# A change to a kernel

A Trainium2 kernel in raw Bass. Each change is traced through the code before it is run; then its result is given, and at the end why.

## The inputs

From the reference program:

~~~python
D_MODEL = 1024
BATCH = 1
SEQ = 512
DEPTH = 1
DEC_BATCH = 1
DEC_SEQ = 2048
PAST_LEN = 128
GRID_W = 64
GLA_HEADS = 4
GLA_DK = 64
GLA_DV = 128
GLA_LOWRANK = 16
GLA_TAU = 16.0
GLA_CHUNK = 64
NA_HEADS = 8
NA_DH = 64
NA_WIN_R = 8
NA_WIN_C = 16
NA_QBLOCK_C = 16
NA_BAND_C = 32
MIX_W = GLA_HEADS * GLA_DV + NA_HEADS * NA_DH
D_FF = 2816
CONV_W = 3
LN_EPS = 1e-5
RMS_EPS = 1e-6
DEEPNORM_ALPHA = (2.0 * DEPTH) ** 0.25
DEEPNORM_BETA = (8.0 * DEPTH) ** -0.25
IN_SIZES = (GLA_HEADS * GLA_DK, GLA_HEADS * GLA_DK, GLA_HEADS * GLA_DV, GLA_HEADS * GLA_DV,
            2 * GLA_LOWRANK, NA_HEADS * NA_DH, NA_HEADS * NA_DH, NA_HEADS * NA_DH)
IN_W = sum(IN_SIZES)
kernel_name = 'hymba_gla_natten_deepnorm_encoder'
_drawn_inputs = setup_inputs
def setup_inputs(seed: int = 0) -> dict:
    key = jax.random.key(seed)
    ks = jax.random.split(key, 24)
    nrm = lambda k, shape, scale: jax.random.normal(k, shape, jnp.float32) * scale
    gain = lambda k, shape: 1.0 + 0.02 * jax.random.normal(k, shape, jnp.float32)
    return {
        'x_prompt': nrm(ks[0], (BATCH, SEQ, D_MODEL), 1.0),
        'x_sample': nrm(ks[1], (DEC_BATCH, DEC_SEQ, D_MODEL), 1.0),
        'ln_in_g': gain(ks[2], (D_MODEL,)),
        'ln_in_b': nrm(ks[3], (D_MODEL,), 0.02),
        'w_in': nrm(ks[4], (DEPTH, D_MODEL, IN_W), D_MODEL ** -0.5),
        'gla_gate_w_fwd': nrm(ks[5], (DEPTH, GLA_LOWRANK, GLA_HEADS * GLA_DK), GLA_LOWRANK ** -0.5),
        'gla_gate_b_fwd': nrm(ks[6], (DEPTH, GLA_HEADS * GLA_DK), 0.1),
        'gla_gate_w_bwd': nrm(ks[7], (DEPTH, GLA_LOWRANK, GLA_HEADS * GLA_DK), GLA_LOWRANK ** -0.5),
        'gla_gate_b_bwd': nrm(ks[8], (DEPTH, GLA_HEADS * GLA_DK), 0.1),
        'gla_norm_g': gain(ks[9], (DEPTH, GLA_DV)),
        'na_rpb': nrm(ks[10], (DEPTH, NA_HEADS, 2 * NA_WIN_R - 1, 2 * NA_WIN_C - 1), 0.1),
        'w_out': nrm(ks[11], (DEPTH, MIX_W, D_MODEL), DEEPNORM_BETA * MIX_W ** -0.5),
        'ln1_g': gain(ks[12], (DEPTH, D_MODEL)),
        'ln1_b': nrm(ks[13], (DEPTH, D_MODEL), 0.02),
        'w_up': nrm(ks[14], (DEPTH, D_MODEL, 2 * D_FF), D_MODEL ** -0.5),
        'conv_w': nrm(ks[15], (DEPTH, CONV_W, 2 * D_FF), CONV_W ** -0.5),
        'conv_b': nrm(ks[16], (DEPTH, 2 * D_FF), 0.02),
        'w_down': nrm(ks[17], (DEPTH, D_FF, D_MODEL), DEEPNORM_BETA * D_FF ** -0.5),
        'ln2_g': gain(ks[18], (DEPTH, D_MODEL)),
        'ln2_b': nrm(ks[19], (DEPTH, D_MODEL), 0.02),
    }
def setup_inputs(seed=0):
    import zlib
    import numpy as np
    out = dict(_drawn_inputs(seed))
    spreads = {}
    factors = {'gla_gate_w_fwd': 3.559,
     'gla_gate_b_fwd': 8.0,
     'gla_gate_w_bwd': 3.74,
     'gla_gate_b_bwd': 8.0,
     'gla_norm_g': 8.0,
     'na_rpb': 8.0,
     'ln1_g': 2.77,
     'conv_b': 6.759,
     'ln2_g': 8.43,
     'ln2_b': 8.253,
     'ln1_b': 6.307}
    for name, (base, spread) in spreads.items():
        noise = np.random.default_rng([zlib.crc32(name.encode()), seed]).standard_normal(out[name].shape)
        drawn = base * np.exp(spread * noise) if base else spread * noise
        out[name] = __import__('jax').numpy.asarray(drawn.astype(out[name].dtype))
    for name, factor in factors.items():
        out[name] = (out[name] * factor).astype(out[name].dtype)
    return out
~~~

## The kernel

This version passes the check below. Parts that the changes do not touch are left out, as marked.

~~~python
from contextlib import ExitStack
import concourse.bass as bass
from concourse import mybir
import numpy as np
ALU = mybir.AluOpType
ACT = mybir.ActivationFunctionType
F32 = mybir.dt.float32
F32R = mybir.dt.float32r
I32 = mybir.dt.int32
AX_X = mybir.AxisListType.X
P = 128
D = 1024
KC = D // P
T_PROMPT, T_SAMPLE = 512, 2048
TOK = T_PROMPT + T_SAMPLE
BLK = 512
NBLK = TOK // BLK
TPB = BLK // P
# ... lines 19 to 24 left out
FC = D_FF // P
LN_EPS, RMS_EPS = 1e-5, 1e-6
ALPHA = 2.0 ** 0.25
# ... lines 28 to 39 left out
def three_pass(pe, out, lhs, rhs, first, last, skip=False):
# ... lines 41 to 45 left out
    def __init__(self, nc, ctx, stage, cleared=False):
        self.nc, self.ctx, self.stage, self.cleared = nc, ctx, stage, cleared
        self.sems = []
    def sb(self, name, shape, dt=F32):
        return self.ctx.enter_context(self.nc.sbuf_tensor(f"{self.stage}_{name}", shape, dt))
    def ps(self, name, shape, dt=F32):
        return self.ctx.enter_context(self.nc.psum_tensor(f"{self.stage}_{name}", shape, dt))
    def sem(self, name):
        if self.cleared:
            return self.nc.alloc_semaphore(name=f"{self.stage}_{name}")
        self.sems.append(self.ctx.enter_context(self.nc.semaphore(f"{self.stage}_{name}")))
        return self.sems[-1]
# ... lines 58 to 74 left out
SEQS = ((0, T_PROMPT // CHUNK), (T_PROMPT // CHUNK, NCHUNK))
CPB = BLK // CHUNK
IN_AT = {0: [45, 53, 61, 69, 77], 1: [49, 57, 65, 73, 81], 2: [109, 113, 117, 121, 125], 3: [129, 133, 137, 141, 145]}
OUT_AT = {0: [96, 99, 102, 105, 108], 1: [112, 116, 120, 124, 128], 2: [144, 148, 152, 155, 158],
          3: [160, 163, 166, 169, 172]}
TAIL = 4
def project_gla(nc, x, ln_g, ln_b, w_pass, w_lr, w_gate, b_gate, norm_g, ident_in, causal_in,
                rpb_pad, xln, xt_s, qk_s, lr_s, kq_s, tok_v, tok_g, tok_nv, rpb_rep, mix_hi, mix_lo):
    ins = sorted(((h, b) for h in range(GLA_H) for b in range(NBLK)), key=lambda hb: IN_AT[hb[0]][hb[1]])
# ... lines 84 to 116 left out
    with nc.cleanup_on_exit(), ExitStack() as ctx:
        st = Store(nc, ctx, "front", cleared=True)
# ... lines 119 to 129 left out
        stats, agg = st.sb("stats", [P, TILES, 2, 6]), st.sb("agg", [P, TILES, 2])
        std, rstd = (st.sb(n, [P, TILES]) for n in ("std", "rstd"))
        eps, rms_eps = st.sb("eps", [P, 1]), st.sb("rms_eps", [P, 1])
# ... lines 133 to 152 left out
        acc = st.ps("acc", [P, UNITS, BLK])
        bank = st.ps("bank", [P, 4, BLK])
        ps_z, ps_k, ps_u = bank[:, 0, :], bank[:, 1, :], bank[:, 2:4, :]
        ps_f, ps_b, ps_o, ps_w = (bank[:, i, :] for i in range(4))
        consts_in, gains_in, consts_set = st.sem("consts_in"), st.sem("gains_in"), st.sem("consts_set")
# ... lines 158 to 402 left out
            def root(T):
                act.wait_ge(measured, 2 * (T + 1))
                act.activation(std[:, T % TILES:T % TILES + 1], agg[:, T % TILES, 1:2], ACT.Sqrt,
                               bias=eps[:, 0:1]).then_inc(rooted, 1)
            def split(m):
                act.wait_ge(w_in[m % RAWS], 16 * (m // RAWS + 1))
                w_place_free(act, m)
                act.activation(w[:, m % WRING, 0, :], raw[:, m % RAWS, :], ACT.Copy).then_inc(w_hi, 1)
# ... lines 411 to 419 left out
            def evict(n, u):
                blk = n // KC
                if u < UNITS - 1:
                    act.wait_ge(acc_done, blk * (UNITS - 1) + u + 1)
                else:
                    act.wait_ge(stepped, n + 1)
                need(act, out_stored[u], 16 * stored_by(blk))
                if blk in VG_BLOCKS:
                    act.activation(out[:, u, VG_W:], acc[:, u, VG_W:], ACT.Silu).then_inc(gated, 1)
                else:
                    act.activation(out[:, u, :], acc[:, u, :], ACT.Copy).then_inc(copied[u], 1)
# ... lines 431 to 533 left out
        def _(dve):
            def measure(T):
                s = T % TILES
                dve.wait_ge(x_in[s], 16 * (T // TILES + 1))
                for half in range(2):
                    ins_ = dve.bn_stats(stats[:, s, half, :], region[:, s, half * BLK:(half + 1) * BLK])
                ins_.then_inc(measured, 1)
                dve.wait_ge(measured, 2 * T + 1)
                dve.bn_aggr(agg[:, s, :], stats[:, s].rearrange("p h s -> p (h s)")).then_inc(measured, 1)
# ... lines 543 to 552 left out
            def split(m):
                dve.wait_ge(w_hi, m + 1)
                dve.tensor_tensor(w[:, m % WRING, 1, :], raw[:, m % RAWS, :], w[:, m % WRING, 0, :].bitcast(F32),
                                  ALU.subtract).then_inc(w_lo, 1)
# ... lines 557 to 564 left out
            def evict(n, u):
                blk = n // KC
                if blk in VG_BLOCKS:
                    dve.wait_ge(gated, VG_BLOCKS.index(blk) * UNITS + u + 1)
                else:
                    dve.wait_ge(acc_done, blk * (UNITS - 1) + u + 1)
                need(dve, out_stored[u], 16 * stored_by(blk))
                width = VG_W if blk in VG_BLOCKS else BLK
                dve.tensor_copy(out[:, u, 0:width], acc[:, u, 0:width]).then_inc(copied[u], 1)
# ... lines 574 to 656 left out
            for n in range(-1, STEPS):
# ... lines 658 to 668 left out
                if p == 0:
                    if n + TURN_AHEAD < PER_PASS:
                        slice_lo(n + TURN_AHEAD)
                    if b + 1 < NBLK and kc < TPB:
                        T = (b + 1) * TPB + kc
# ... lines 674 to 838 left out
ROWS_U = BLK // GRID_W
# ... lines 840 to 842 left out
BIAS_ROWS, BIAS_COLS = 16, 48
# ... lines 844 to 848 left out
TABLE_ROWS = 48
# ... lines 850 to 852 left out
PARTS = ((8, 4, 12, 4), (20, 0, 16, 12), (36, 0, 12, 16), (0, 4, 8, 20))
# ... lines 854 to 857 left out
N_WRING, N_XRING, N_AHEAD, N_S = 12, 8, 6, 4
# ... lines 859 to 870 left out
def natten(nc, xt_s, w_pair, tok_v, rpb_rep, col_mask, row_mask, ident_in, mix_hi, mix_lo):
# ... lines 872 to 878 left out
    with nc.cleanup_on_exit(), ExitStack() as ctx:
        st = Store(nc, ctx, "near", cleared=True)
        ident = st.sb("ident", [P, P])
        cmask, rmask = st.sb("cmask", [P, 3, BAND]), st.sb("rmask", [P, TABLE_ROWS])
        bias = st.sb("bias", [P, 2, BIAS_ROWS, BIAS_COLS])
        table = st.sb("table", [P, 2, 3, TABLE_ROWS, BAND])
# ... lines 885 to 895 left out
        acc = st.ps("acc", [P, 3, BLK])
# ... lines 897 to 899 left out
        consts_in, bias_in = st.sem("consts_in"), st.sem("bias_in")
# ... lines 901 to 1018 left out
            def split(m):
                act.wait_ge(w_in[m % RAWS], 16 * (m // RAWS + 1))
                w_place_free(act, m)
                act.activation(w[:, m % N_WRING, 0, 0:P], raw[:, m % RAWS, 0:P], ACT.Copy, scale=DH ** -0.5)
                act.activation(w[:, m % N_WRING, 0, P:], raw[:, m % RAWS, P:], ACT.Copy).then_inc(w_hi, 1)
            def evict(n):
                B, b = n // KC, where(n)[1]
                act.wait_ge(acc_done, B + 1)
                act.activation(q[:, 0, b, :].rearrange("p (b a c) -> p a b c", b=NQB, c=QB_C),
                               acc[:, (2 * B) % 3, :].rearrange("p (a b c) -> p a b c", b=NQB, c=QB_C), ACT.Copy).then_inc(qk_hi, 1)
                act.wait_ge(stepped, n + 1)
                act.activation(k[:, 0, b * BLK:(b + 1) * BLK], acc[:, (2 * B + 1) % 3, :], ACT.Copy).then_inc(qk_hi, 1)
# ... lines 1031 to 1061 left out
            def split(m):
                dve.wait_ge(w_hi, m + 1)
                hi = w[:, m % N_WRING, 0, :].bitcast(F32)
                dve.scalar_tensor_tensor(w[:, m % N_WRING, 1, 0:P], raw[:, m % RAWS, 0:P], DH ** -0.5, hi[:, 0:P],
                                         ALU.mult, ALU.subtract)
                dve.tensor_tensor(w[:, m % N_WRING, 1, P:], raw[:, m % RAWS, P:], hi[:, P:], ALU.subtract).then_inc(w_lo, 1)
            def evict(n):
                B, b = n // KC, where(n)[1]
                dve.wait_ge(qk_hi, 2 * B + 1)
                order = "p (b a c) -> p a b c"
                dve.tensor_tensor(q[:, 1, b, :].rearrange(order, b=NQB, c=QB_C),
                                  acc[:, (2 * B) % 3, :].rearrange("p (a b c) -> p a b c", b=NQB, c=QB_C),
                                  q[:, 0, b, :].bitcast(F32).rearrange(order, b=NQB, c=QB_C), ALU.subtract).then_inc(qk_lo, 1)
                dve.wait_ge(qk_hi, 2 * B + 2)
                dve.tensor_tensor(k[:, 1, b * BLK:(b + 1) * BLK], acc[:, (2 * B + 1) % 3, :],
                                  k[:, 0, b * BLK:(b + 1) * BLK].bitcast(F32), ALU.subtract).then_inc(qk_lo, 1)
# ... lines 1078 to 1125 left out
        def _(pe):
# ... lines 1127 to 1155 left out
            def turn(j):
                groups = UNITS_NA[jobs[j][1]][1]
                if j == 0:
                    pe.wait_ge(consts_in, 48)
                for side in range(2):
                    pe.wait_ge(p_done, 2 * j + side + 1)
                    need(pe, pt_dve if side else pt_act, j)
                    for g in range(groups):
                        mm = pe.transpose(ps_t[:, side, g * P:(g + 1) * P], s[:, j % N_S, side, g * P:(g + 1) * P], ident[:])
                    mm.then_inc(t_done, 1)
            def weigh_values(j):
# ... lines 1167 to 1177 left out
                for g in range(groups):
                    for side in range(2):
                        mm = pe.matmul(ps_o[half_of(side), cb * P:(cb + 1) * P], v[:, first + g, cb, half_of(side)],
# ... lines 1181 to 1191 left out
HALF = D // 2
EDGE = 2
NBANK = 4
NW = 4
NRAW = 2
NGK = KC
GK_AHEAD = 6
UNITS_UP = 2 * FC
# ... lines 1200 to 1205 stand in the diff
    for b in range(NBLK):
        table += [(UP, b, u) for u in range(UNITS_UP)]
        if b + 1 < NBLK:
            table += [(MIX, b + 1, j) for j in range(SLOTS_MIX)]
        table += [(DOWN, b, j) for j in range(SLOTS_DOWN)]
    return table
def trunk(nc, xln, mix_hi, mix_lo, w_out, w_up, w_down, wo_s, wu_s, wd_s, conv, ln1_g, ln1_b, ln2_g, ln2_b, ident_in,
          x1, y_all):
    table = slot_table()
    place = {key: n for n, key in enumerate(table)}
    fresh = [b == 0 for _, b, _ in table]
# ... lines 1217 to 1227 left out
    with ExitStack() as ctx:
        st = Store(nc, ctx, "trunk")
# ... lines 1230 to 1237 left out
        gain1, shift1 = st.sb("gain1", [P, D]), st.sb("shift1", [P, D])
        gain2, shift2 = st.sb("gain2", [P, D]), st.sb("shift2", [P, D])
        cw = st.sb("cw", [P, FC, 2, 4])
        ident = st.sb("ident", [P, P])
# ... lines 1242 to 1250 stand in the diff
        acc = raw[:].rearrange("p a (b n) -> p a b n", b=2)
        y_last = g[0:1, 0:2, :].rearrange("p a n -> p (a n)")
        ps_h = st.ps("ps_h", [P, NBANK, BLK])
        ps_f = st.ps("ps_f", [P, TPB, HALF])
        consts_in, consts_set = st.sem("consts_in"), st.sem("consts_set")
        raw_in = [st.sem(f"raw_in_{i}") for i in range(NRAW)]
        w_in = [st.sem(f"w_in_{i}") for i in range(NW)]
        w_stored = [st.sem(f"w_stored_{i}") for i in range(NW)]
        m_in = [st.sem(f"m_in_{kc}") for kc in range(KC)]
        w_used = st.sem("w_used")
        split_hi, split_lo = st.sem("split_hi"), st.sem("split_lo")
        h_out = st.sem("h_out")
        edge_set, edge_saved, conv_step = st.sem("edge_set"), st.sem("edge_saved"), st.sem("conv_step")
        silu_done, g_done = st.sem("silu_done"), st.sem("g_done")
        gk_hi, gk_lo, gk_used = st.sem("gk_hi"), st.sem("gk_lo"), st.sem("gk_used")
        f_done, added = st.sem("f_done"), st.sem("added")
# ... lines 1267 to 1273 stand in the diff
        last_step, last_silu, acc_step = st.sem("last_step"), st.sem("last_silu"), st.sem("acc_step")
# ... lines 1275 to 1281 stand in the diff
        def evicted(b, stage):
# ... lines 1283 to 1290 stand in the diff
            at = T_PROMPT - 1 + (b - 1) * BLK + t * P
            skip = int(b == 1 and t == 0)
            return slice(at + skip, at + P), skip
        def tok(b, t):
            return slice(b * BLK + t * P, b * BLK + (t + 1) * P)
        def ring_free(eng, n):
            if n >= NW:
# ... lines 1298 to 1303 stand in the diff
            if b == LAST and stage == DOWN and j >= NW:
                eng.wait_ge(acc_step, 4 * (j - NW + 1))
            if b == 1:
                first = place[stage, 0, j]
                eng.wait_ge(w_stored[first % NW], 16 * (store_no[first] + 1))
            src = (wo_s, wu_s, wd_s)[stage][j]
            eng.dma_start(w[:, n % NW].bitcast(F32), src).then_inc(w_in[n % NW], 16)
# ... lines 1311 to 1330 left out
        def _(sp):
# ... lines 1332 to 1344 left out
            for n, (stage, b, j) in enumerate(table):
                if fresh[n]:
# ... lines 1347 to 1349 left out
                    src = (w_out, w_up, w_down)[stage][j]
                    sp.dma_start(raw[:, fi % NRAW], src).then_inc(raw_in[fi % NRAW], 16)
# ... lines 1352 to 1355 left out
                    if n == 5:
                        sp.dma_start(gain1[:], ln1_g.partition_broadcast(P)).then_inc(consts_in, 16)
# ... lines 1358 to 1365 stand in the diff
                    if n % 2 == 0:
                        load_split(sp, n)
                if stage == UP and b < LAST and 10 <= j < 10 + KC:
                    load_m(b + 1, j - 10)
        @block.gpsimd
        def _(pool):
            def load_rows(b, stage, t):
# ... lines 1373 to 1379 left out
                else:
                    rows, skip = out_rows(b, t)
# ... lines 1382 to 1391 left out
            def store_x1(b, t):
                pool.wait_ge(ln1_step, (b * TPB + t + 1) * 3)
                pool.dma_start(x1[tok(b, t), :], y[:, t, :]).then_inc(x1_stored[t], 16)
            def finish(b, t):
                k = b * TPB + t
                pool.wait_ge(centred, k + 1)
                pool.tensor_tensor(y[:, t, :], y[:, t, :], gain2[:], ALU.mult).then_inc(gained, 1)
                pool.wait_ge(gained, 2 * k + 1)
                pool.tensor_tensor(y[:, t, :], y[:, t, :], shift2[:], ALU.add).then_inc(gained, 1)
# ... lines 1401 to 1411 stand in the diff
                        finish(b - 1, t)
                if b < LAST:
                    for t in range(TPB):
                        load_rows(b + 1, MIX, t)
                    for t in range(TPB):
                        store_x1(b + 1, t)
                for t in range(TPB):
# ... lines 1419 to 1431 stand in the diff
        @block.scalar
        def _(act):
            def split(n):
                fi = fresh_no[n]
                act.wait_ge(raw_in[fi % NRAW], 16 * (fi // NRAW + 1))
# ... lines 1437 to 1444 stand in the diff
            def turn_out(b, t):
# ... lines 1446 to 1452 stand in the diff
                i, at = c % 2, 1 if b == 0 else EDGE
                act.wait_ge(w_used, place[UP, b, u] + 1)
                need(act, g_done, b * FC + c - 1)
# ... lines 1456 to 1459 left out
                act.activation(tt[:, i, s, :], ps_h[:, u % NBANK, :], ACT.Identity, bias=tap[:, 3:4],
                               scale=tap[:, at:at + 1]).then_inc(h_out, 1)
# ... lines 1462 to 1464 left out
            def split_g(b, r):
                k = r % FC
                act.wait_ge(g_done, b * FC + k + 1)
                gk_free(act, b, r)
                act.activation(m[:, 0, r % NGK, :], g[:, k, :], ACT.Copy).then_inc(gk_hi, 1)
            act.wait_ge(consts_set, 5)
            split(0)
            split(1)
            for n, (stage, b, j) in enumerate(table):
                ahead(n)
# ... lines 1475 to 1486 stand in the diff
                of, steps = gk_steps(stage, b, j)
                for r in steps:
                    split_g(of, r)
                if stage == DOWN:
                    if j == 0:
                        if b < LAST:
                            root(b + 1, MIX)
                        else:
                            act.wait_ge(last_step, 4)
# ... lines 1496 to 1511 stand in the diff
                fi = fresh_no[n]
                dve.wait_ge(split_hi, fi + 1)
# ... lines 1514 to 1537 stand in the diff
                    ins = measure(b, stage, 1, t)
                ins.then_inc(stats_done, 1)
                dve.wait_ge(stats_done, k + 1)
                for t in range(TPB):
                    ins = dve.bn_aggr(agg[:, t, :], stats[:, t].rearrange("p h s -> p (h s)"))
                ins.then_inc(var_done, 1)
# ... lines 1544 to 1547 left out
            def inverse(b, stage):
                k = norms(b, stage)
                dve.wait_ge(std_done, k + 1)
                dve.reciprocal(rstd[:], std[:]).then_inc(rstd_done, 1)
            def centre(b, stage, t, sem):
                dve.wait_ge(rstd_done, norms(b, stage) + 1)
                dve.tensor_scalar(y[:, t, :], y[:, t, :], agg[:, t, 0:1], rstd[:, t:t + 1],
                                  ALU.subtract, ALU.mult).then_inc(sem, 1)
# ... lines 1556 to 1563 stand in the diff
                dve.tensor_tensor(y[:, t, :], y[:, t, :], shift1[:], ALU.add).then_inc(ln1_step, 1)
            def turn_out(b, t):
                for half in range(2):
# ... lines 1567 to 1573 stand in the diff
                if b:
                    e = ((b - 1) * FC + c) * 2 + s
                    need(dve, edge_saved, e + 1 - 2 * FC if b > 1 else 0)
                    need(dve, conv_step, (b * UNITS_UP + 2 * c + s - 4) * 2 + 2)
                    dve.tensor_copy(hb[:, c % 2, s, 0:EDGE], carry[:, c, s, :]).then_inc(edge_set, 1)
            def product(b, c):
                i = c % 2
                dve.wait_ge(silu_done, b * FC + c + 1)
# ... lines 1582 to 1627 left out
            def last_rows(j):
                n = place[DOWN, LAST, j]
                half, pair = divmod(j, SLOTS_DOWN // 2)
                dve.wait_ge(w_in[n % NW], 16 * load_no[n])
                for i in range(2):
                    for hl in range(2):
# ... lines 1634 to 1636 left out
                        dve.scalar_tensor_tensor(a, w[:, n % NW, hl, i * HALF:(i + 1) * HALF].bitcast(F32),
                                                 last_g[:, 2 * pair + i:2 * pair + i + 1], a,
                                                 ALU.mult, ALU.add).then_inc(acc_step, 1)
            dve.memset(eps[:], LN_EPS).then_inc(consts_set, 1)
            dve.memset(ones[:], 1.0).then_inc(consts_set, 1)
            dve.memset(carry[:], 0.0).then_inc(consts_set, 1)
            dve.memset(hb[:, :, :, 0:1], 0.0).then_inc(consts_set, 1)
            dve.memset(hb[:, :, :, BLK + 1:BLK + 2], 0.0).then_inc(consts_set, 1)
            dve.wait_ge(consts_set, 5)
            split(0)
# ... lines 1647 to 1659 stand in the diff
                        statistics(b - 1, DOWN)
                    if b and 4 <= j < 4 + TPB:
                        if j == 4:
                            inverse(b - 1, DOWN)
                        centre(b - 1, DOWN, j - 4, centred)
                    up(b, j)
                    if j == UNITS_UP - 1:
                        product(b, FC - 1)
# ... lines 1668 to 1681 stand in the diff
                    if b < LAST:
                        if j == 0:
                            inverse(b + 1, MIX)
# ... lines 1685 to 1690 left out
                            last_product()
                        last_rows(j)
                    if j == SLOTS_DOWN // 2 - 1:
# ... lines 1694 to 1731 stand in the diff
                if fresh[n]:
                    pe.wait_ge(split_lo, fresh_no[n] + 1)
# ... lines 1734 to 1748 stand in the diff
                if u == 0:
                    pe.wait_ge(xt_lo, (b + 1) * TPB * 2)
                if u >= NBANK:
                    pe.wait_ge(h_out, b * UNITS_UP + u - NBANK + 1)
                for kc in range(KC):
                    cols = slice(kc * P, (kc + 1) * P)
                    mm = three_pass(pe, ps_h[:, u % NBANK, :], (w[:, n % NW, 0, cols], w[:, n % NW, 1, cols]),
# ... lines 1756 to 1759 left out
            def add_to(n, t, i, lhs, first, last, ps=ps_f):
                cols, out = slice(t * P, (t + 1) * P), slice(i * HALF, (i + 1) * HALF)
                return three_pass(pe, ps[:, t, :], (lhs[0][:, cols], lhs[1][:, cols]),
                                  (w[:, n % NW, 0, out], w[:, n % NW, 1, out]), first, last)
            def mix(n, b, j):
                half, pair = divmod(j, SLOTS_MIX // 2)
# ... lines 1766 to 1769 left out
                for t, i in ([(t, i) for t in range(TPB) for i in range(2)] if closing else
# ... lines 1771 to 1774 left out
                    mm = add_to(n, t, i, (m[:, 0, k], m[:, 1, k]), k == 0, k == KC - 1, ps_h if half and b == 0 else ps_f)
# ... lines 1776 to 1778 left out
            def down(n, b, j):
                half, pair = divmod(j, SLOTS_DOWN // 2)
                closing = pair == SLOTS_DOWN // 2 - 1
                for t, i in ([(t, i) for t in range(TPB) for i in range(2)] if closing else
# ... lines 1783 to 1785 left out
                    if t == 0:
                        pe.wait_ge(gk_lo, b * 2 * FC + r + 1)
                    if k == 0:
                        bank_free(b, DOWN, half, t)
                    mm = add_to(n, t, i, (m[:, 0, r % NGK], m[:, 1, r % NGK]), k == 0, k == FC - 1)
                    if i == 0 and t == TPB - 1:
                        mm.then_inc(gk_used, 1)
# ... lines 1793 to 1818 stand in the diff
    xln, x1 = scratch("xln", TOK, D), scratch("x1", TOK, D)
    xt_s, qk_s = scratch("xt_s", NBLK, KC, P, 2, BLK), scratch("qk_s", GLA_H, P, TOK)
    lr_s, kq_s = scratch("lr_s", 4 * LOWRANK, TOK), scratch("kq_s", GLA_H, NBLK, P, 2, BLK)
# ... lines 1822 to 1839 left out
    half = GLA_H * DV // 2
# ... lines 1841 to 1877 left out
    y_all = nc.dram_tensor("y_all", (TOK, D), F32, kind="ExternalOutput").ap()
# ... lines 1879 to 1882 left out
~~~

## The check

Each version is built for the chip and then run in the instruction-level simulator with its race detector on. The run must end, and the outputs must be finite and agree with the reference within bounds. A version can fail by a data race, a semaphore race, a deadlock, NaN or inf, wrong values, a read of memory that it has not written, or a refusal by the build. The simulator fills memory that was never written with NaN and refuses most reads of bytes that still belong to an earlier tile. The race detector takes semaphore waits and drains, with what follows from them, as order. Queue order serves between TensorE's matmuls and transposes, except in the row-tile case below; on another engine it does not order a compute instruction's write after an earlier compute instruction's read, whatever the distance. It also counts as data races, when nothing orders them, two engines on one PSUM bank and 32-partition quadrant, reads included; two matmuls from different row tiles of one tiling mode into one bank and quadrant; and two Pool instructions in which different Q7 cores both read or both write the same 16 partitions, the cores being counted from each operand's start partition. A wait on an engine's compute instruction covers its earlier compute instructions. Most reads of SBUF or PSUM bytes last written under another tensor's name are refused, padding included.

## Change 1, to the kernel above

~~~diff
--- before.py
+++ after.py
@@ -1200,6 +1200,7 @@
 SLOTS_MIX = 2 * KC // 2
 SLOTS_DOWN = FC
 MIX, UP, DOWN = range(3)
+MIX_GROUP, DOWN_GROUP = NW, 3
 S0_TOK = T_PROMPT
 def slot_table():
     table = [(MIX, 0, half * (SLOTS_MIX // 2) + pair) for pair in range(SLOTS_MIX // 2) for half in range(2)]
@@ -1242,9 +1243,8 @@
         carry = st.sb("carry", [P, FC, 2, EDGE])
         stats, agg = st.sb("stats", [P, TPB, 2, 6]), st.sb("agg", [P, TPB, 2])
         std, rstd, eps = st.sb("std", [P, TPB]), st.sb("rstd", [P, TPB]), st.sb("eps", [P, 1])
-        offset = st.sb("offset", [P, TPB])
         stats_last, agg_last = st.sb("stats_last", [1, 2, 6]), st.sb("agg_last", [1, 2])
-        std_last, rstd_last, offset_last = (st.sb(f"{n}_last", [1, 1]) for n in ("std", "rstd", "offset"))
+        std_last, rstd_last = (st.sb(f"{n}_last", [1, 1]) for n in ("std", "rstd"))
         last_t = st.sb("last_t", [P, 2, 2, FC])
         last_g = st.sb("last_g", [P, FC])
         ones = st.sb("ones", [P, 1])
@@ -1267,7 +1267,9 @@
         y_in = [st.sem(f"y_in_{t}") for t in range(TPB)]
         stats_done, var_done, std_done, rstd_done = (st.sem(n) for n in ("stats_done", "var_done", "std_done", "rstd_done"))
         ln1_step, centred, gained = st.sem("ln1_step"), st.sem("centred"), st.sem("gained")
-        centre_set, end_gained = st.sem("centre_set"), st.sem("end_gained")
+        tile_done, tile_stats, tile_var = st.sem("tile_done"), st.sem("tile_stats"), st.sem("tile_var")
+        tile_std, tile_rstd, end_gained = st.sem("tile_std"), st.sem("tile_rstd"), st.sem("end_gained")
+        late_in = st.sem("late_in")
         x1_stored = [st.sem(f"x1_stored_{t}") for t in range(TPB)]
         y_stored = [st.sem(f"y_stored_{t}") for t in range(TPB)]
         tr_done, xt_hi, xt_lo = st.sem("tr_done"), st.sem("xt_hi"), st.sem("xt_lo")
@@ -1275,7 +1277,10 @@
         last_sum, last_in, last_out = st.sem("last_sum"), st.sem("last_in"), st.sem("last_out")
         block = ctx.enter_context(nc.Block())
         LAST = NBLK - 1
+        MIX_CLOSES, DOWN_CLOSES = SLOTS_MIX - MIX_GROUP, SLOTS_DOWN - DOWN_GROUP
         EVICTS = 2 * TPB
+        END_ORDER = (0, 1, TPB, 2, 3)
+        MIX_LAST = SLOTS_MIX - 1
         def need(eng, sem, value):
             if value > 0:
                 eng.wait_ge(sem, value)
@@ -1283,8 +1288,10 @@
             if stage == MIX:
                 return EVICTS * (2 * b - 1 if b else 0)
             return EVICTS * (2 * b + (2 if b < LAST else 1))
+        def rows_in(b, stage):
+            return evicted(b, stage) // EVICTS
         def norms(b, stage):
-            return evicted(b, stage) // EVICTS
+            return rows_in(b, stage) - 1
         def out_rows(b, t):
             if b == 0:
                 return slice(t * P, (t + 1) * P), 0
@@ -1298,6 +1305,10 @@
                 eng.wait_ge(w_used, n - NW + 1)
                 if fresh[n - NW]:
                     eng.wait_ge(w_stored[n % NW], 16 * (store_no[n - NW] + 1))
+        def turn_bank(b, t, half):
+            if b == 0:
+                return (ps_f, ps_h)[half][:, t, :]
+            return ps_h[:, 2 * (t % 2) + half, :]
         def load_split(eng, n):
             stage, b, j = table[n]
             ring_free(eng, n)
@@ -1358,8 +1369,9 @@
                         sp.dma_start(shift1[:], ln1_b.partition_broadcast(P)).then_inc(consts_in, 16)
                         sp.dma_start(ident[:], ident_in).then_inc(consts_in, 16)
                         sp.dma_start(cw[:], conv).then_inc(consts_in, 16)
-                        sp.dma_start(gain2[:], ln2_g.partition_broadcast(P)).then_inc(consts_in, 16)
-                        sp.dma_start(shift2[:], ln2_b.partition_broadcast(P)).then_inc(consts_in, 16)
+                    if n == SLOTS_MIX + 4:
+                        sp.dma_start(gain2[:], ln2_g.partition_broadcast(P)).then_inc(late_in, 16)
+                        sp.dma_start(shift2[:], ln2_b.partition_broadcast(P)).then_inc(late_in, 16)
                 else:
                     while unstored:
                         store_fresh(unstored.pop(0))
@@ -1401,11 +1413,12 @@
                 pool.wait_ge(gained, 2 * k + 2)
                 rows, skip = out_rows(b, t)
                 pool.dma_start(y_all[rows, :], y[skip:P, t, :]).then_inc(y_stored[t], 16)
+            pool.wait_ge(w_used, 1)
             for t in range(TPB):
                 load_rows(0, MIX, t)
-            pool.wait_ge(consts_in, 96)
             for t in range(TPB):
                 store_x1(0, t)
+            pool.wait_ge(late_in, 32)
             for b in range(NBLK):
                 if b:
                     for t in range(TPB):
@@ -1419,13 +1432,12 @@
                     load_rows(b, DOWN, t)
             pool.wait_ge(gk_lo, LAST * 2 * FC + FC + 2)
             pool.dma_start(y_last, x1[TOK - 1:TOK, :]).then_inc(last_in, 16)
-            finish(LAST, 0)
-            for i, t in enumerate(range(1, TPB)):
-                rows, skip = out_rows(LAST, t)
-                pool.wait_ge(end_gained, 2 * (i + 1))
-                pool.dma_start(y_all[rows, :], y[:, t, :]).then_inc(y_stored[t], 16)
-            pool.wait_ge(end_gained, 2 * TPB)
-            pool.dma_start(y_all[TOK - 1:TOK, :], y_last).then_inc(last_out, 16)
+            for i in END_ORDER:
+                pool.wait_ge(end_gained, 2 * (END_ORDER.index(i) + 1))
+                if i < TPB:
+                    pool.dma_start(y_all[out_rows(LAST, i)[0], :], y[:, i, :]).then_inc(y_stored[i], 16)
+                else:
+                    pool.dma_start(y_all[TOK - 1:TOK, :], y_last).then_inc(last_out, 16)
             for t in range(TPB):
                 pool.wait_ge(y_stored[t], 16 * NBLK)
             pool.wait_ge(last_out, 16)
@@ -1437,8 +1449,11 @@
                 ring_free(act, n)
                 act.activation(w[:, n % NW, 0], raw[:, fi % NRAW], ACT.Copy).then_inc(split_hi, 1)
             def ahead(n):
-                if n + 2 < len(table) and fresh[n + 2]:
+                if n + 2 < len(table) and fresh[n + 2] and n not in (MIX_LAST - 1, MIX_LAST):
                     split(n + 2)
+            def tile_root(i, std_of, agg_of, eps_of):
+                act.wait_ge(tile_var, i + 1)
+                act.activation(std_of, agg_of[:, 1:2], ACT.Sqrt, bias=eps_of).then_inc(tile_std, 1)
             def root(b, stage):
                 act.wait_ge(var_done, norms(b, stage) + 1)
                 act.activation(std[:], agg[:, :, 1], ACT.Sqrt, bias=eps[:, 0:1]).then_inc(std_done, 1)
@@ -1446,7 +1461,7 @@
                 for half in range(2):
                     act.wait_ge(tr_done, (b * TPB + t) * 2 + half + 1)
                     act.activation(xt[:, 0, half * 4:half * 4 + 4, t * P:(t + 1) * P],
-                                   ps_h[:, 2 * (t % 2) + half, :].rearrange("p (c n) -> p c n", n=P),
+                                   turn_bank(b, t, half).rearrange("p (c n) -> p c n", n=P),
                                    ACT.Copy).then_inc(xt_hi, 1)
             def up(b, u):
                 c, s = divmod(u, 2)
@@ -1475,12 +1490,19 @@
                 load = n + NW - 1
                 if load < len(table) and load % 2 and not fresh[load]:
                     load_split(act, load)
+                if n == MIX_LAST:
+                    for t in range(TPB):
+                        tile_root(t, std[:, t:t + 1], agg[:, t, :], eps[:, 0:1])
+                        if t == 2:
+                            turn_out(0, 0)
+                    turn_out(0, 1)
+                    split(MIX_LAST + 1)
+                    turn_out(0, 2)
+                    turn_out(0, 3)
+                    split(MIX_LAST + 2)
                 if stage == UP:
                     if b == 0 and j == 0:
-                        root(0, MIX)
-                        for t in range(TPB):
-                            turn_out(0, t)
-                        act.wait_ge(consts_in, 96)
+                        act.wait_ge(consts_in, 64)
                     if b and j == 3:
                         root(b - 1, DOWN)
                     up(b, j)
@@ -1496,16 +1518,11 @@
                             act.activation(last_t[:, 1, 0, :], last_t[:, 0, 0, :], ACT.Silu).then_inc(last_silu, 1)
                     if b < LAST and 2 <= j < 2 + TPB:
                         turn_out(b + 1, j - 2)
-            for t in range(TPB):
-                act.wait_ge(var_done, 2 * NBLK - 1 + t + 1)
-                act.activation(std[:, t:t + 1], agg[:, t, 1:2], ACT.Sqrt, bias=eps[:, 0:1]).then_inc(std_done, 1)
-                act.wait_ge(centre_set, t + 1)
-                act.activation(y[:, t, :], y[:, t, :], ACT.Identity, bias=offset[:, t:t + 1],
-                               scale=rstd[:, t:t + 1]).then_inc(centred, 1)
-            act.wait_ge(var_done, 2 * NBLK - 1 + TPB + 1)
-            act.activation(std_last[:], agg_last[:, 1:2], ACT.Sqrt, bias=eps[0:1, 0:1]).then_inc(std_done, 1)
-            act.wait_ge(centre_set, TPB + 1)
-            act.activation(y_last, y_last, ACT.Identity, bias=offset_last[:], scale=rstd_last[:]).then_inc(centred, 1)
+            for i in END_ORDER:
+                if i < TPB:
+                    tile_root(TPB + END_ORDER.index(i), std[:, i:i + 1], agg[:, i, :], eps[:, 0:1])
+                else:
+                    tile_root(TPB + END_ORDER.index(i), std_last[:], agg_last[:], eps[0:1, 0:1])
         @block.vector
         def _(dve):
             def split(n):
@@ -1514,24 +1531,51 @@
                 dve.tensor_tensor(w[:, n % NW, 1], raw[:, fi % NRAW], w[:, n % NW, 0].bitcast(F32),
                                   ALU.subtract).then_inc(split_lo, 1)
             def ahead(n):
-                if n + 2 < len(table) and fresh[n + 2]:
+                if n + 2 < len(table) and fresh[n + 2] and n not in (MIX_LAST - 1, MIX_LAST):
                     split(n + 2)
             def evict(b, stage, half, tiles=range(TPB)):
                 e = evicted(b, stage) + half * TPB
                 for t in tiles:
                     if half == 0:
-                        dve.wait_ge(y_in[t], 16 * (norms(b, stage) + 1))
+                        dve.wait_ge(y_in[t], 16 * (rows_in(b, stage) + 1))
                     if t < TPB - 1:
-                        dve.wait_ge(f_done, e // TPB * (TPB - 1) + t + 1)
+                        dve.wait_ge(f_done, (e // TPB - 2) * (TPB - 1) + t + 1)
                     else:
                         last = SLOTS_MIX if stage == MIX else SLOTS_DOWN
                         dve.wait_ge(w_used, place[stage, b, (half + 1) * last // 2 - 1] + 1)
-                    part = y[:, t, half * HALF:(half + 1) * HALF]
-                    src = ps_h if (b, stage, half) == (0, MIX, 1) else ps_f
-                    dve.scalar_tensor_tensor(part, part, ALPHA, src[:, t, :], ALU.mult, ALU.add).then_inc(added, 1)
+                    add_rows(t, half, ps_f)
+            def add_rows(t, half, src):
+                part = y[:, t, half * HALF:(half + 1) * HALF]
+                dve.scalar_tensor_tensor(part, part, ALPHA, src[:, t, :], ALU.mult, ALU.add).then_inc(added, 1)
             def measure(b, stage, half, t):
                 dve.wait_ge(added, evicted(b, stage) + half * TPB + t + 1)
                 return dve.bn_stats(stats[:, t, half, :], y[:, t, half * HALF:(half + 1) * HALF])
+            def tile_norm(i, rows, stats_of, agg_of, std_of, rstd_of, gain_of, shift_of, done, base):
+                dve.wait_ge(tile_stats, i + 1)
+                dve.bn_aggr(agg_of, stats_of).then_inc(tile_var, 1)
+                dve.wait_ge(tile_var, i + 1)
+                dve.scalar_tensor_tensor(rows, rows, agg_of[:, 0:1], gain_of, ALU.subtract, ALU.mult).then_inc(done, 1)
+                dve.wait_ge(tile_std, i + 1)
+                dve.reciprocal(rstd_of, std_of).then_inc(tile_rstd, 1)
+                dve.wait_ge(tile_rstd, i + 1)
+                dve.wait_ge(done, base + 1)
+                return dve.scalar_tensor_tensor(rows, rows, rstd_of, shift_of, ALU.mult, ALU.add)
+            def first_norm(t):
+                dve.wait_ge(y_in[t], 16)
+                if t < TPB - 1:
+                    dve.wait_ge(tile_done, t + 1)
+                else:
+                    dve.wait_ge(w_used, SLOTS_MIX)
+                for half, src in enumerate((ps_f, ps_h)):
+                    add_rows(t, half, src)
+                for half in range(2):
+                    dve.wait_ge(added, 2 * t + half + 1)
+                    ins = dve.bn_stats(stats[:, t, half, :], y[:, t, half * HALF:(half + 1) * HALF])
+                ins.then_inc(tile_stats, 1)
+                if t == 0:
+                    dve.wait_ge(consts_in, 64)
+                tile_norm(t, y[:, t, :], stats[:, t].rearrange("p h s -> p (h s)"), agg[:, t, :], std[:, t:t + 1],
+                          rstd[:, t:t + 1], gain1[:], shift1[:], ln1_step, 3 * t).then_inc(ln1_step, 2)
             def statistics(b, stage):
                 k = norms(b, stage)
                 for t in range(TPB):
@@ -1556,8 +1600,6 @@
             def norm1(b, t):
                 centre(b, MIX, t, ln1_step)
                 k = (b * TPB + t) * 3
-                if b == 0 and t == 0:
-                    dve.wait_ge(consts_in, 96)
                 dve.wait_ge(ln1_step, k + 1)
                 dve.tensor_tensor(y[:, t, :], y[:, t, :], gain1[:], ALU.mult).then_inc(ln1_step, 1)
                 dve.wait_ge(ln1_step, k + 2)
@@ -1567,7 +1609,7 @@
                     dve.wait_ge(xt_hi, (b * TPB + t) * 2 + half + 1)
                     at = (slice(None), slice(half * 4, half * 4 + 4), slice(t * P, (t + 1) * P))
                     dve.tensor_tensor(xt[:, 1, half * 4:half * 4 + 4, t * P:(t + 1) * P],
-                                      ps_h[:, 2 * (t % 2) + half, :].rearrange("p (c n) -> p c n", n=P),
+                                      turn_bank(b, t, half).rearrange("p (c n) -> p c n", n=P),
                                       xt[:, 0, half * 4:half * 4 + 4, t * P:(t + 1) * P].bitcast(F32),
                                       ALU.subtract).then_inc(xt_lo, 1)
             def edge_in(b, c, s):
@@ -1647,13 +1689,17 @@
             split(1)
             for n, (stage, b, j) in enumerate(table):
                 ahead(n)
+                if n == MIX_LAST:
+                    for t in range(TPB):
+                        first_norm(t)
+                        if t == 2:
+                            turn_out(0, 0)
+                    turn_out(0, 1)
+                    split(MIX_LAST + 1)
+                    turn_out(0, 2)
+                    turn_out(0, 3)
+                    split(MIX_LAST + 2)
                 if stage == UP:
-                    if b == 0 and j == 0:
-                        for t in range(TPB):
-                            norm1(0, t)
-                            if t:
-                                turn_out(0, t - 1)
-                        turn_out(0, TPB - 1)
                     if j == 0:
                         edge_in(b, 0, 0)
                     if b and j == 1:
@@ -1668,14 +1714,12 @@
                 of, steps = gk_steps(stage, b, j)
                 for r in steps:
                     split_g(of, r)
-                if stage == MIX:
+                if stage == MIX and b:
                     if j == SLOTS_MIX // 2 - 1:
                         first_half(b, MIX)
                     if j == SLOTS_MIX - 1:
                         evict(b, MIX, 1)
                         statistics(b, MIX)
-                        if b == 0:
-                            inverse(0, MIX)
                 if stage == DOWN:
                     if j == 0 and b == LAST:
                         last_token()
@@ -1694,38 +1738,31 @@
                         first_half(b, DOWN)
                     if j == SLOTS_DOWN - 1 and b < LAST:
                         evict(b, DOWN, 1)
-            end = 2 * NBLK - 1
-            def end_norm(i, agg_of, std_of, rstd_of, offset_of, stats_of):
-                dve.wait_ge(stats_done, end + i + 1)
-                dve.bn_aggr(agg_of, stats_of).then_inc(var_done, 1)
-                dve.wait_ge(std_done, end + i + 1)
-                dve.reciprocal(rstd_of, std_of).then_inc(rstd_done, 1)
-                dve.wait_ge(rstd_done, end + i + 1)
-                dve.tensor_scalar(offset_of, agg_of[:, 0:1], rstd_of, -1.0, ALU.mult, ALU.mult).then_inc(centre_set, 1)
-            for t in range(TPB):
-                evict(LAST, DOWN, 1, [t])
-                measure(LAST, DOWN, 1, t).then_inc(stats_done, 1)
-                end_norm(t, agg[:, t, :], std[:, t:t + 1], rstd[:, t:t + 1], offset[:, t:t + 1],
-                         stats[:, t].rearrange("p h s -> p (h s)"))
-            dve.wait_ge(last_in, 16)
-            dve.wait_ge(last_sum, 1)
-            for half in range(2):
-                part = y_last[:, half * HALF:(half + 1) * HALF]
-                dve.scalar_tensor_tensor(part, part, ALPHA, ps_h[0:1, half, :], ALU.mult, ALU.add).then_inc(added, 1)
-            dve.wait_ge(added, 2 * NBLK * EVICTS + 2)
-            for half in range(2):
-                ins = dve.bn_stats(stats_last[:, half, :], y_last[:, half * HALF:(half + 1) * HALF])
-            ins.then_inc(stats_done, 1)
-            end_norm(TPB, agg_last[:], std_last[:], rstd_last[:], offset_last[:],
-                     stats_last[:].rearrange("p h s -> p (h s)"))
-            def end_gain(i, rows, gain_of, shift_of, order):
-                dve.wait_ge(centred, order)
-                dve.tensor_tensor(rows, rows, gain_of, ALU.mult).then_inc(end_gained, 1)
-                dve.wait_ge(end_gained, 2 * i + 1)
-                dve.tensor_tensor(rows, rows, shift_of, ALU.add).then_inc(end_gained, 1)
-            for i, t in enumerate(range(1, TPB)):
-                end_gain(i, y[:, t, :], gain2[:], shift2[:], LAST * TPB + t + 1)
-            end_gain(TPB - 1, y_last, gain2[0:1, :], shift2[0:1, :], NBLK * TPB + 1)
+            base = evicted(LAST, DOWN) + TPB
+            dve.wait_ge(late_in, 32)
+            for k, i in enumerate(END_ORDER):
+                if i < TPB:
+                    if i < TPB - 1:
+                        dve.wait_ge(tile_done, TPB - 1 + i + 1)
+                    else:
+                        dve.wait_ge(w_used, len(table))
+                    add_rows(i, 1, ps_f)
+                    dve.wait_ge(added, base + sum(2 if o == TPB else 1 for o in END_ORDER[:k]) + 1)
+                    dve.bn_stats(stats[:, i, 1, :], y[:, i, HALF:]).then_inc(tile_stats, 1)
+                    tile_norm(TPB + k, y[:, i, :], stats[:, i].rearrange("p h s -> p (h s)"), agg[:, i, :], std[:, i:i + 1],
+                              rstd[:, i:i + 1], gain2[:], shift2[:], end_gained, 2 * k).then_inc(end_gained, 1)
+                    continue
+                dve.wait_ge(last_in, 16)
+                dve.wait_ge(last_sum, 1)
+                for half in range(2):
+                    part = y_last[:, half * HALF:(half + 1) * HALF]
+                    dve.scalar_tensor_tensor(part, part, ALPHA, ps_h[0:1, half, :], ALU.mult, ALU.add).then_inc(added, 1)
+                dve.wait_ge(added, base + k + 2)
+                for half in range(2):
+                    ins = dve.bn_stats(stats_last[:, half, :], y_last[:, half * HALF:(half + 1) * HALF])
+                ins.then_inc(tile_stats, 1)
+                tile_norm(TPB + k, y_last, stats_last[:].rearrange("p h s -> p (h s)"), agg_last[:], std_last[:], rstd_last[:],
+                          gain2[0:1, :], shift2[0:1, :], end_gained, 2 * k).then_inc(end_gained, 1)
         @block.tensor
         def _(pe):
             def ready(n):
@@ -1734,15 +1771,19 @@
                 else:
                     pe.wait_ge(w_in[n % NW], 16 * load_no[n])
             def turn(b, t):
+                if (b, t) == (0, 0):
+                    pe.wait_ge(consts_in, 64)
                 pe.wait_ge(ln1_step, (b * TPB + t + 1) * 3)
                 for half in range(2):
-                    if t >= 2:
+                    if b == 0:
+                        pe.wait_ge(added, 2 * (t + 1))
+                    elif t >= 2:
                         pe.wait_ge(xt_lo, (b * TPB + t - 2) * 2 + half + 1)
                     else:
                         need(pe, h_out, b * UNITS_UP)
                     for q in range(4):
                         kc = half * 4 + q
-                        mm = pe.transpose(ps_h[:, 2 * (t % 2) + half, q * P:(q + 1) * P],
+                        mm = pe.transpose(turn_bank(b, t, half)[:, q * P:(q + 1) * P],
                                           y[:, t, kc * P:(kc + 1) * P], ident[:])
                     mm.then_inc(tr_done, 1)
             def up(n, b, u):
@@ -1793,26 +1834,68 @@
                     if closing and i == 1 and t < TPB - 1:
                         mm.then_inc(f_done, 1)
                 mm.then_inc(w_used, 1)
+            def mix_group():
+                for t in range(TPB):
+                    if t == TPB - 1:
+                        turn(0, 0)
+                    for n in range(MIX_CLOSES, SLOTS_MIX):
+                        half, pair = divmod(table[n][2], SLOTS_MIX // 2)
+                        if t == 0:
+                            ready(n)
+                        for i in range(2):
+                            k = 2 * pair + i
+                            if t == 0 and half == 0:
+                                pe.wait_ge(m_in[k], 32)
+                            mm = add_to(n, t, i, (m[:, 0, k], m[:, 1, k]), False, k == KC - 1, ps_h if half else ps_f)
+                        if t == TPB - 1:
+                            mm.then_inc(w_used, 1)
+                    if t < TPB - 1:
+                        mm.then_inc(tile_done, 1)
+                for t in range(1, TPB):
+                    turn(0, t)
+            def down_group(n0):
+                for t in range(TPB):
+                    for n in range(n0, len(table)):
+                        pair = table[n][2] - SLOTS_DOWN // 2
+                        if t == 0:
+                            ready(n)
+                        for i in range(2):
+                            k = 2 * pair + i
+                            r = FC + k
+                            if t == 0:
+                                pe.wait_ge(gk_lo, LAST * 2 * FC + r + 1)
+                            mm = add_to(n, t, i, (m[:, 0, r % NGK], m[:, 1, r % NGK]), False, k == FC - 1)
+                        if t == TPB - 1:
+                            mm.then_inc(w_used, 1)
+                    if t < TPB - 1:
+                        mm.then_inc(tile_done, 1)
+                    if t == 1:
+                        last_sums()
+            def last_sums():
+                pe.wait_ge(acc_step, 4 * FC)
+                pe.wait_ge(h_out, NBLK * UNITS_UP)
+                for half in range(2):
+                    pe.matmul(ps_h[0:1, half, :], ones[:], acc[:, 0, half, :], start=True, stop=False)
+                    mm = pe.matmul(ps_h[0:1, half, :], ones[:], acc[:, 1, half, :], start=False, stop=True)
+                mm.then_inc(last_sum, 1)
             for n, (stage, b, j) in enumerate(table):
+                if stage == MIX and b == 0 and n >= MIX_CLOSES:
+                    if n == MIX_CLOSES:
+                        mix_group()
+                    continue
+                if stage == DOWN and b == LAST and j >= DOWN_CLOSES:
+                    if j == DOWN_CLOSES:
+                        down_group(n)
+                    continue
                 ready(n)
                 if stage == MIX:
                     mix(n, b, j)
                 elif stage == UP:
-                    if b == 0 and j == 0:
-                        pe.wait_ge(consts_in, 96)
-                        for t in range(TPB):
-                            turn(0, t)
                     up(n, b, j)
                 else:
                     down(n, b, j)
                     if b < LAST and 2 <= j < 2 + TPB:
                         turn(b + 1, j - 2)
-            pe.wait_ge(acc_step, 4 * FC)
-            pe.wait_ge(h_out, NBLK * UNITS_UP)
-            for half in range(2):
-                pe.matmul(ps_h[0:1, half, :], ones[:], acc[:, 0, half, :], start=True, stop=False)
-                mm = pe.matmul(ps_h[0:1, half, :], ones[:], acc[:, 1, half, :], start=False, stop=True)
-            mm.then_inc(last_sum, 1)
 def encoder(nc, a, y_all):
     def scratch(name, *shape):
         return nc.dram_tensor(name, shape, F32).ap()
~~~

### Trace

1. Hunks in order.
- `MIX_GROUP, DOWN_GROUP = NW, 3`, so `MIX_CLOSES` = 8-4 = 4 and `DOWN_CLOSES` = 22-3 = 19.
- `offset`, `offset_last` and `centre_set` go. `tile_done`, `tile_stats`, `tile_var`, `tile_std`, `tile_rstd` and `late_in` come.
- `rows_in` is the old `norms`; `norms` is one less. `turn_bank` places the block 0 transposes in `ps_f[t]` and `ps_h[t]`.
- SP: gain2/shift2 move to n=12 under `late_in`. Pool: new waits and `END_ORDER` stores.
- ACT and DVE: block 0 norm, turn-outs and splits 8 and 9 move to n=7. The end norm runs per tile.
- PE: `mix_group`, `down_group`, `last_sums`.

2. Block 0 sums. The table starts pair 0 half 0, pair 0 half 1, and so on, so n=4..7 are pairs 2 and 3 in both halves. Slots 0..3 open all eight banks at k=0; `mix_group` adds k=4..7 with first False, and ends at `k == KC - 1`. Every k reaches every tile once. `w_used` rises only at t=3, once per n, to 8. `ring_free` for split 7 needs `w_used` 4, given by slots 0..3. `ahead(5)` is the last ordinary split, so `ready(4..7)` are all met.

3. Can the n=7 block deadlock? PE: tiles 0, 1, 2 (`tile_done` 1..3), turn(0,0), tile 3, turns 1..3, then `ready(8)`. DVE: norms 0, 1, 2, turn_out 0, norm 3, turn_out 1, split 8, turn_outs 2 and 3, split 9. ACT: roots 0, 1, 2, turn_out 0, root 3, turn_out 1, split 8, turn_outs 2 and 3, split 9. turn(0,0) needs `ln1_step` 3, from norm 0 after `tile_done` 1. DVE norm 3 needs `w_used` 8, which PE reaches without waiting for turn_out 0. Split 8 needs `w_used` 5, already met, and DVE's part needs `split_hi` 9 from ACT. PE turns 2 and 3 need `ln1_step` 9 and 12, both before split 8 on DVE. The orders have no cycle.

4. Constants. gain1, shift1, ident and cw make 4*16 = 64, as every new `consts_in` wait asks. They are issued at SP's n=5, while DVE first asks at n=7; the printed splits up to 7 do not need them. gain2/shift2 give `late_in` 32 at n=12. Pool waits for it only after `store_x1(0, t)`, so UP 0 is not held by it. Pool's `w_used` 1 comes from slot 0, which reads no y. The body of `load_rows` is left out.

5. PSUM at turn(0,t): transposes overwrite `ps_f[t]` and `ps_h[t]`, last read by `add_rows(t, 0/1)`. PE has `added >= 2(t+1)`; first_norm makes exactly two increments per tile, so both reads are complete. Tile 3's matmuls meanwhile use banks 3 of each tensor; turn(0,0) uses banks 0. ACT reads a bank after `tr_done`, DVE after `xt_hi` of that half. UP 0 then waits `xt_lo >= 8`, covering every block 0 read. MIX 1 writes `ps_f` later on PE, so the new transposed contents of `ps_f` are covered by the same wait, whatever the unseen `bank_free` adds.

6. Is the tile norm ordered on its own queue? VectorE's queue does not make a same-engine read after write safe, as the Trainium skill's Vector engine page says. Each `bn_stats` has its `added` wait (2t+half+1). `bn_aggr` follows `tile_stats`, the first `scalar_tensor_tensor` follows `tile_var`, the second follows both `tile_rstd` and `done`. The in-place write over what `bn_stats` read is covered by `tile_stats`. The arithmetic is (y-mean)*gain, then *rstd+shift: the layer norm. Scalars are [P,1] in SBUF; `add_rows` has one PSUM tensor.

7. `ln1_step`: 3t+1 after the first pass, then `then_inc(ln1_step, 2)` gives 3t+3. PE and Pool wait 3(t+1), and the DVE wait is 3t+1. Is an increment of 2 legal? The Trainium skill's overview says compute semaphores go by 1, in contrast with DMA's 16; no printed builder rule refuses 2 on a compute instruction. Some risk stays here. No wait aims at the skipped value in block 0: `norm1` now serves b>=1 from 12 on.

8. Counters for later norms. `norms(1, MIX)` = 8/8-1 = 0, and the first shared `stats_done`, `var_done`, `std_done` and `rstd_done` increments are now from (1, MIX). (0, DOWN) gives 1. `y_in` keeps `rows_in + 1`, since block 0 still loads once. `f_done`: block 0's MIX gives none; (1,MIX,0) has e//4-2 = 0, wait t+1. (LAST,DOWN,0) has e=72, 16*3+t+1; eight MIX and eight DOWN halves precede it. Exact.

9. Reuse of agg, std, rstd and stats after block 0. DVE waited `tile_var`, `tile_rstd`, `ln1_step` of each first pass; the last pass reading rstd of tile 3 precedes turn(0,3), whose `xt_hi` DVE waits on. At the end, prior uses were closed by `std_done`, `rstd_done` and the `ln1_step` waits inside `norm1`. ACT's rewrite of std is behind `tile_var`.

10. `down_group`: slots j=19..21, k=16..21, r=38..43. It never increments `gk_used`; who needs it? r=43 reuses the place of r=35, consumed in slot 17 or earlier (k=13). No later split waits. Ring: slot 21 needs slot 17 used and `acc_step` 4*18; both come before the group. DVE's `last_rows` for j up to 21 needs only loads, so `acc_step` reaches 88 = 4*22 without the group finishing. `last_sums` after tile 1 can go ahead; it writes ps_h banks 0 and 1, with `h_out` waited.

11. End counts. base = 72+4 = 76. DVE waits: k=0 77, k=1 78, k=2 80 after two adds, k=3 81, k=4 82. `tile_done` 4, 5, 6 for tiles 0, 1, 2; tile 3 uses `w_used` of the whole table. `tile_stats`, `tile_var`, `tile_std` and `tile_rstd` run 5..9 in the same `END_ORDER` on both engines. `end_gained` steps 2k+1, 2k+2; Pool waits 2, 4, 6, 8, 10 in that order. Each `y_stored[t]` gets four `finish` stores and one final, 80 = 16*5. `y_last` is loaded before use through `last_in`, and its statistics, root and gain rows all have one partition.

12. Removed waits. The old `consts_in` 96 for gain2/shift2 is replaced by `late_in` on Pool and on DVE before the end loop. ACT no longer touches y, so `centred` serves only `finish` with k 0..15, fed by `centre` for blocks 0..3.

13. Weighing: no cycle, unordered pair or wrong count follows from the printed lines. The riskiest new access is the block 0 transpose into `ps_f[t]` in the middle of the mix sums, closed by `pe.wait_ge(added, 2 * (t + 1))` and later by `xt_lo >= 8`. The remaining doubt is the increment of 2 and unseen `load_rows` and `bank_free` lines. The forecast is a pass.

Verdict before the run: it passes the check (chance of passing: 85 in 100).

### Result

The version passed the check. It also gave the right result on a Trainium2 chip.

## Why change 1 passed

A near version deadlocked:

~~~text
DeadlockException: Deadlock detected!
simulate(): machine quiescent with 6 timeline(s) still parked — deadlock:
  Core 0: DVE waits for ACT, ACT waits for SP, SP waits for DVE.
  Core 0: DVE is stuck at I-19246 (TensorTensor, kernel.py:1531): trunk_split_hi (Sem121) is 8 and must be >= 11. ACT I-16581 (Activation, kernel.py:1451) would add 1, but comes 1 instruction after I-16580, where ACT is stuck; 65 more instructions would add to it.
[cut]
~~~

From that version to this one (the hunks that bear on the fault; one other is left out):

~~~diff
--- before.py
+++ after.py
@@ -1492,15 +1491,16 @@
                 if load < len(table) and load % 2 and not fresh[load]:
                     load_split(act, load)
+                if n == MIX_LAST:
+                    for t in range(TPB):
+                        tile_root(t, std[:, t:t + 1], agg[:, t, :], eps[:, 0:1])
+                        if t == 2:
+                            turn_out(0, 0)
+                    turn_out(0, 1)
+                    split(MIX_LAST + 1)
+                    turn_out(0, 2)
+                    turn_out(0, 3)
+                    split(MIX_LAST + 2)
                 if stage == UP:
                     if b == 0 and j == 0:
-                        for t in range(TPB):
-                            tile_root(t, std[:, t:t + 1], agg[:, t, :], eps[:, 0:1])
-                            if t == 2:
-                                turn_out(0, 0)
-                        turn_out(0, 1)
-                        split(MIX_LAST + 1)
-                        turn_out(0, 2)
-                        turn_out(0, 3)
-                        split(MIX_LAST + 2)
                         act.wait_ge(consts_in, 64)
                     if b and j == 3:
@@ -1690,15 +1690,15 @@
             for n, (stage, b, j) in enumerate(table):
                 ahead(n)
+                if n == MIX_LAST:
+                    for t in range(TPB):
+                        first_norm(t)
+                        if t == 2:
+                            turn_out(0, 0)
+                    turn_out(0, 1)
+                    split(MIX_LAST + 1)
+                    turn_out(0, 2)
+                    turn_out(0, 3)
+                    split(MIX_LAST + 2)
                 if stage == UP:
-                    if b == 0 and j == 0:
-                        for t in range(TPB):
-                            first_norm(t)
-                            if t == 2:
-                                turn_out(0, 0)
-                        turn_out(0, 1)
-                        split(MIX_LAST + 1)
-                        turn_out(0, 2)
-                        turn_out(0, 3)
-                        split(MIX_LAST + 2)
                     if j == 0:
                         edge_in(b, 0, 0)
@@ -1852,4 +1852,6 @@
                     if t < TPB - 1:
                         mm.then_inc(tile_done, 1)
+                for t in range(1, TPB):
+                    turn(0, t)
             def down_group(n0):
                 for t in range(TPB):
@@ -1890,7 +1892,4 @@
                     mix(n, b, j)
                 elif stage == UP:
-                    if b == 0 and j == 0:
-                        for t in range(1, TPB):
-                            turn(0, t)
                     up(n, b, j)
                 else:
~~~

The easiest break is the order of splits 8, 9 and 10. `n not in (MIX_LAST - 1, MIX_LAST)` skips splits 8 and 9 in `ahead`, so the norm block must issue them before `ahead(8)` calls split(10). Here `if n == MIX_LAST:` places that block at n=7 on ACT and DVE, so they come first.

The near version ran the block under `if b == 0 and j == 0:` at n=8, after `ahead(8)`. DVE therefore reached split(10) early, where `dve.wait_ge(split_hi, fi + 1)` asks for 11. The message shows exactly that: `trunk_split_hi` "is 8 and must be >= 11", at I-19246. ACT stands at I-16580, one before its own split. The instruction is not named, but it is likely `raw_in`, since SP is named, and SP likely waits for DVE to free raw (those lines are left out). Even without that wait the hang stays: ACT's early split could only raise 8 to 9, and its next instructions are `tile_root`, whose `tile_var` DVE gives only after split(10). The deciding rule comes from the code and the message: queue order plus cumulative counts.

The PE lines prevent a second cycle, not run on its own. Formerly `ready(8)` (`split_lo` 9) stood before turns 1 to 3, yet DVE's split(8) followed `turn_out(0, 1)`. Now `for t in range(1, TPB): turn(0, t)` ends `mix_group`, before `ready(8)`.

The trace in hindsight. The forecast was right. Step 3 decided it: it lists both engines' order at n=7 and puts PE's turns before `ready(8)`, which closes the PE cycle. It did not compare `ahead(8)` with splits 8 and 9, nor follow `raw_in` through SP, so the near version's cycle was closed only by the listed order, not by a test. On recount, step 9 names the wrong waits for the end: the last earlier reads of agg and rstd are those of `centre(3, DOWN, t, centred)` in UP 4, after the last `norm1`. They are closed by Pool's `pool.wait_ge(centred, k + 1)` in `finish`, the row loads that Pool issues after it, and DVE's `y_in` wait in `evict`, so the conclusion stands. Step 10's "needs only loads" rests on left-out lines of `last_rows`, and steps 4 and 5 leave `load_rows` and `bank_free` unseen. The result settles step 7's doubt: `then_inc(ln1_step, 2)` is accepted by build and simulator, and the version was right on the chip.

To carry over. When a look-ahead skips some items and another block issues them later, check on every engine that the block comes before the look-ahead's next item, because waits such as `split_hi >= fi + 1` count items in order; check also that no engine waits for those items before giving what the block needs.
